# A change to a kernel

A Trainium2 kernel in raw Bass. Each change is traced through the code before it is run; then its result is given, and at the end why.

## The inputs

From the reference program:

~~~python
D_MODEL = 1024
BATCH = 1
SEQ = 512
DEPTH = 1
EPS = 1e-6
ATTN_GROUPS = ((128, 1), (512, 4), (2048, 16))
N_GROUPS = 3
HEADS_PER_GROUP = 8
HEAD_DIM = 64
ATTN_WIDTH = HEADS_PER_GROUP * HEAD_DIM
N_ATTN_HEADS = N_GROUPS * HEADS_PER_GROUP
ATTN_QKV_COLS = N_GROUPS * 3 * ATTN_WIDTH
NUM_BUCKETS = 32
REL_MAX_DISTANCE = 1024
NEG_INF = -1e30
HG_HEADS = 8
HG_DK = D_MODEL // HG_HEADS
HG_DV = D_MODEL // HG_HEADS
HG_WIDTH = HG_HEADS * HG_DV
HG_CHUNK = 32
SPLIT_SIZES = (ATTN_QKV_COLS, ATTN_WIDTH, HG_WIDTH, HG_WIDTH, HG_WIDTH, HG_WIDTH, HG_WIDTH, D_MODEL, D_MODEL)
IN_COLS = ATTN_QKV_COLS + ATTN_WIDTH + 5 * HG_WIDTH + 2 * D_MODEL
DEPTH_2 = 2
GRID_W = 64
CTX_LEN = 256
ROPE_BASE = 10000.0
Q_BLOCK = 128
MLA_HEADS = D_MODEL // 128
MLA_NOPE = 64
MLA_ROPE = 32
MLA_QK = MLA_NOPE + MLA_ROPE
MLA_V = 64
Q_LORA = 3 * D_MODEL // 8
KV_LORA = D_MODEL // 4
MLA_IN = Q_LORA + KV_LORA + MLA_ROPE
CONV_CH = D_MODEL // 2
CONV_K = 31
EVEN_IN = MLA_IN + 2 * CONV_CH
def setup_inputs(seed=0):
    out = dict(first_inputs(seed))
    for name, value in second_inputs(seed + 1).items():
        if name != "x":
            out[name + "_2"] = value
    return out
def setup_inputs(seed=0):
    import zlib
    import numpy as np
    out = dict(_drawn_inputs(seed))
    spreads = {}
    factors = {'norm_w': 3.387,
     'q_norm_w': 8.0,
     'k_norm_w': 8.0,
     'rel_bias': 3.243,
     'lb_fwd': 2.718,
     'lb_bwd': 2.696,
     'hg_norm_w': 6.39,
     'ada_b_2': 3.071,
     'norm1_g_2': 4.514,
     'norm2_g_2': 3.748,
     'mla_q_norm_2': 8.0,
     'mla_w_uq_2': 3.321,
     'mla_kv_norm_2': 8.0,
     'mla_q_g_2': 8.0,
     'mla_k_g_2': 8.0,
     'cv_dw_b_2': 8.0,
     'cv_ln_g_2': 6.342,
     'cv_ln_b_2': 27.902,
     'rw_w2_2': 7.208,
     'rw_a2_2': 3.444,
     'rw_k_k_2': 200.0,
     'rw_k_a_2': 30.043,
     'rw_r_k_2': 3.926,
     'rw_gn_g_2': 64.0,
     'rw_gn_b_2': 200.0,
     'na_q_g_2': 21.482,
     'na_k_g_2': 22.069,
     'na_rpb_2': 25.338,
     'rw_a0_2': 3.941}
    for name, (base, spread) in spreads.items():
        noise = np.random.default_rng([zlib.crc32(name.encode()), seed]).standard_normal(out[name].shape)
        drawn = base * np.exp(spread * noise) if base else spread * noise
        out[name] = jnp.asarray(drawn.astype(out[name].dtype))
    for name, factor in factors.items():
        out[name] = (out[name] * factor).astype(out[name].dtype)
    return out
~~~

## The kernel

This version passes the check below. Parts that the changes do not touch are left out, as marked.

~~~python
from contextlib import ExitStack, contextmanager
import math
import numpy as np
import concourse.bass as bass
from concourse import mybir
F32 = mybir.dt.float32
I32 = mybir.dt.int32
U32 = mybir.dt.uint32
ALU = mybir.AluOpType
ACT = mybir.ActivationFunctionType
AX = mybir.AxisListType
P = 128
D = 1024
KT = D // P
SEQ = 512
CTX = 256
NT = SEQ // P
NC = CTX // P
NX = NT + NC
ALLTOK = SEQ + CTX
# ... lines 21 to 25 left out
NG = len(GROUPS)
AH = 8
HD = 64
AW = AH * HD
# ... lines 30 to 35 left out
OFF_Q = OFF_GA + AW
# ... lines 37 to 45 left out
MLA_IN = QL + KVL + ROPE
CONV_CH, CONV_K = D // 2, 31
GRID_W = 64
RH, RN = 8, 64
RD = RH * RN
LORA = 64
RW_IN = 3 * RD + 4 * LORA + 128
NA_H, NA_D, WIN_H, WIN_W = 8, 64, 8, 16
NE = 16
CAP_X = 2 * SEQ // NE
CAP_C = 2 * CTX // NE
class Signal:
    def __init__(self, nc, name):
        self.sem = nc.alloc_semaphore(name)
        self.n = 0
    def one(self):
        self.n += 1
        return 1
    def sixteen(self):
        self.n += 16
        return 16
class Core:
# ... lines 68 to 70 left out
        self.step = Signal(nc, f"step_done_{side}")
        self.landed = Signal(nc, f"data_landed_{side}")
        self.stored = Signal(nc, f"data_stored_{side}")
# ... lines 74 to 76 left out
        self.link_v = Signal(nc, f"vector_link_{side}")
        self.weights = [Signal(nc, f"weights_landed_{i}_{side}") for i in range(2)]
        self.other = None
        self.ident = None
# ... lines 81 to 86 left out
    def settle(self, eng):
        eng.wait_ge(self.step.sem, self.step.n)
        eng.wait_ge(self.landed.sem, self.landed.n)
        eng.wait_ge(self.stored.sem, self.stored.n)
# ... lines 91 to 104 stand in the diff
        q.wait_ge(self.landed.sem, self.landed.n)
        q.wait_ge(self.emptied_v.sem, self.emptied_v.n)
        q.wait_ge(self.emptied_s.sem, self.emptied_s.n)
        q.dma_start(dst, src, allow_slow_non_contiguous=True).then_inc(self.stored.sem, self.stored.sixteen())
    @contextmanager
    def scope(self):
        with ExitStack() as es:
            def sb(name, shape, dt=F32, side=None):
                self.names += 1
                return es.enter_context(self.nc.sbuf_tensor(f"{name}_{self.side[0]}{self.names}", list(shape), dt,
                                                            side=side or self.side))
            yield sb
# ... lines 117 to 123 left out
        for eng in (nc.sync, nc.vector, nc.scalar):
# ... lines 125 to 128 left out
        for eng in (nc.sync, nc.tensor, nc.vector, nc.scalar):
# ... lines 130 to 143 left out
def linked(eng, sig, ins):
    ins.then_inc(sig.sem, sig.one())
    eng.wait_ge(sig.sem, sig.n)
def bc(ap, n):
    return bass.AP(ap.tensor, ap.offset, [list(x) for x in ap.ap] + [[0, n]])
def mid(ap, n):
    a = [list(x) for x in ap.ap]
# ... lines 151 to 162 stand in the diff
    f0, g0 = core.filled.n, len(core.emptied_by)
    v, s = core.emptied_v.n, core.emptied_s.n
# ... lines 165 to 172 left out
    arrived = {}
    for c, (slot, sem, count) in enumerate(early):
        arrived[first_of(c)] = (sem, count)
        core.slot_free[slot] = f0 + last_of(c) + 1
    for c in range(len(early), chunks):
# ... lines 178 to 180 left out
        for ins in load(sp, c, core.ring[slot]):
            ins.then_inc(core.weights[slot].sem, core.weights[slot].sixteen())
# ... lines 183 to 193 stand in the diff
            pe.wait_ge(*arrived[i])
        if g0 + i >= nb:
# ... lines 196 to 233 left out
    cols = src.shape[-1]
# ... lines 235 to 239 left out
    early = []
# ... lines 241 to 244 left out
        landed = core.weights[slot]
# ... lines 246 to 249 left out
def dense(core, xT, kt, tokens, w, c0, ncols, take, transposed=False, who=None, width=512, ready=True, tiles=None,
# ... lines 251 to 286 left out
    def load(sp, c, slot):
        n = min(width, ncols - c * width)
        return [weight_load(slot[:, :kt, :n], w, kt, c0 + c * width, n)(sp)]
    products(core, len(groups), fill, taken, who or turns, chunks, load,
             lambda c: last[c], lambda c: first[c], ready, early, between)
def transposes(core, jobs, ident, who=None):
    def fill(pe, i, bank):
        off = 0
        for src in jobs[i][1]:
            p, f = src.shape[0], src.shape[1]
            ins = pe.transpose(bank[:f, off:off + p], src, ident[:p, :p])
            off += p
        return ins
    def take(eng, i, bank):
        dst, srcs = jobs[i][0], jobs[i][1]
        f, total = srcs[0].shape[1], sum(s.shape[0] for s in srcs)
        src = bank[:f, :total]
        if len(dst.shape) == 3:
            src = src.rearrange("p (a b) -> p a b", b=dst.shape[2])
        if len(dst.shape) == 4:
            src = src.rearrange("p (a b c) -> p a b c", b=dst.shape[2], c=dst.shape[3])
        return copy(core, eng, dst, src)
# ... lines 309 to 316 stand in the diff
    dve.wait_ge(step.sem, step.n)
    dve.reciprocal(ss, ss).then_inc(step.sem, step.one())
# ... lines 319 to 335 stand in the diff
            act.activation(out[:, t], x[:, t], ACT.Copy, scale=ss[:, t:t + 1]).then_inc(step.sem, step.one())
def rms_heads_by_stages(core, x, heads, n, gain, scale=1.0):
    dve, act = core.nc.vector, core.nc.scalar
    step, landed, stored = core.step, core.landed, core.stored
    with core.scope() as sb:
        sq = sb("squares", [P, heads, n])
        ss = sb("square_sums", [P, heads])
# ... lines 343 to 346 left out
        dve.tensor_reduce(ss[:, :], sq[:, :, :], AX.X, ALU.add).then_inc(step.sem, step.one())
        dve.wait_ge(step.sem, step.n)
        dve.tensor_scalar(ss[:, :], ss[:, :], 1.0 / n, EPS, ALU.mult, ALU.add).then_inc(step.sem, step.one())
        act.wait_ge(step.sem, step.n)
        act.activation(ss[:, :], ss[:, :], ACT.Sqrt).then_inc(step.sem, step.one())
        yield True
        dve.wait_ge(step.sem, step.n)
        dve.reciprocal(ss[:, :], ss[:, :]).then_inc(step.sem, step.one())
        if scale != 1.0:
            dve.wait_ge(step.sem, step.n)
            dve.tensor_scalar(ss[:, :], ss[:, :], scale, None, ALU.mult).then_inc(step.sem, step.one())
        dve.wait_ge(step.sem, step.n)
        if gain is not None:
            dve.wait_ge(core.landed.sem, core.landed.n)
        dve.tensor_tensor(x, x, bc(ss[:, :], n), ALU.mult).then_inc(step.sem, step.one())
        if gain is not None:
            dve.wait_ge(step.sem, step.n)
            dve.tensor_tensor(x, x, mid(gain, heads), ALU.mult).then_inc(step.sem, step.one())
def rms_heads(core, x, heads, n, gain, scale=1.0):
# ... lines 366 to 369 left out
    step, landed, stored = core.step, core.landed, core.stored
# ... lines 371 to 391 left out
COLS = (slice(0, 256), slice(256, 384), slice(384, 512))
# ... lines 393 to 400 left out
    for g, (window, dil) in enumerate(GROUPS):
# ... lines 402 to 413 left out
    tri = np.zeros((2, 3, P, P), f)
    for d in range(2):
        a, b = (s, t) if d == 0 else (t, s)
        tri[d, 0] = same & (a <= b)
        tri[d, 1] = same & (a > b)
        tri[d, 2] = same & (a < b)
# ... lines 420 to 453 left out
def transpose_tokens(core, x, xT, nt, ident):
    kt = x.shape[2] // P
    jobs = []
# ... lines 457 to 461 left out
def first_norm(core, I, C, X, x_landed, h, hT):
    nc = core.nc
    dve, act = nc.vector, nc.scalar
    step = core.step
    with core.scope() as sb:
        w = sb("norm_w", [P, D])
        ss = sb("square_sums", [P, NT])
        junk = sb("squares", [P, D])
        load_rows(core, w[:, :], I["norm_w"], 0, D)
        for t in range(NT):
# ... lines 472 to 477 stand in the diff
            dve.wait_ge(x_landed[t].sem, x_landed[t].n)
            dve.scalar_tensor_tensor(out=h[:, t], in0=X[:, t], scalar=ss[:, t:t + 1], in1=w[:, :],
                                     op0=ALU.mult, op1=ALU.mult).then_inc(step.sem, step.one())
        scaled = step.n - NT
        core.nc.tensor.wait_ge(core.landed.sem, core.landed.n)
# ... lines 483 to 492 left out
def first_attention(core, I, C, X, x_landed, hT, ya, scratch):
    nc = core.nc
    dve, act = nc.vector, nc.scalar
    step, landed, stored = core.step, core.landed, core.stored
# ... lines 497 to 507 left out
            gain = sb("gain", [P, NG, HD])
# ... lines 509 to 673 left out
        src, dst = t_bank[n % 2], pT[:, h % 2, t, :]
# ... lines 675 to 714 left out
    for eng in (pe, dve, act):
# ... lines 716 to 729 left out
    for eng in (pe, dve, act, nc.sync):
# ... lines 731 to 736 left out
    step = core.step
# ... lines 738 to 740 left out
    pair = sb("pair_rows", [AH, PAIRS, P])
# ... lines 742 to 746 left out
        src, g = (top, den)[i // NG], i % NG
# ... lines 748 to 751 left out
        dst = (m, w)[i // NG][:, i % NG, :]
# ... lines 753 to 795 left out
    step = core.step
# ... lines 797 to 812 left out
    step = core.step
    top = sb("top", [P, 2, D])
    for d, src in enumerate((I["lb_fwd"], I["lb_bwd"])):
# ... lines 816 to 837 left out
    step = core.step
# ... lines 839 to 846 left out
        tri = sb("sums_in_chunk", [P, 2, 2, P])
# ... lines 848 to 978 left out
    landed, copied = core.weights[1], core.emptied_s
    summed, stored = Signal(nc, "gate_summed"), Signal(nc, "gate_stored")
# ... lines 981 to 1013 left out
    step, landed, stored = core.step, core.landed, core.stored
    with core.scope() as sb:
        hT = sb("hT", [P, KT, SEQ])
# ... lines 1017 to 1031 left out
    step, landed = core.step, core.landed
# ... lines 1033 to 1036 left out
        w = sb("gain", [P, 1])
# ... lines 1038 to 1048 left out
        early = []
# ... lines 1050 to 1068 left out
        dve.tensor_copy(spread[:, :, :], bc(C["ident"][:HH, :HH], P)).then_inc(shifted.sem, shifted.one())
# ... lines 1070 to 1100 left out
        for gate, signal in ((zb, zb_landed), (za, za_landed)):
# ... lines 1102 to 1117 left out
        for eng in (act, dve):
            eng.wait_ge(context_landed.sem, context_landed.n)
SH1, SC1, G1, SH2, SC2, G2 = range(6)
MOD = 6 * D
def modulation(core, I, C, mod_dram):
    nc = core.nc
    sp, pe, dve, act = nc.sync, nc.tensor, nc.vector, nc.scalar
    step, emptied, landed = core.step, core.emptied_v, core.weights[0]
    TILES, STRIP = 4, P // 4
# ... lines 1127 to 1129 left out
    with core.scope() as sb:
        rows = sb("conditions", [2 * KT, P])
# ... lines 1132 to 1148 left out
        def load(i):
            block, k = i // KT, i % KT
            if i:
                sp.wait_ge(used.sem, i)
            sp.dma_start(slot[:, :], dram(I["ada_w_2"][block // per], k * P * MOD + block % per * W, [[MOD, P], [1, W]])) \
                .then_inc(landed.sem, landed.sixteen())
            if k == 0:
                if block:
                    sp.wait_ge(kept.sem, kept.n)
                for q in range(TILES):
                    sp.dma_start(mod[q * STRIP:q * STRIP + 2, :],
                                 dram(I["ada_b_2"], block * W + q * BANK, [[0, 2], [1, BANK]])) \
                        .then_inc(biases.sem, biases.sixteen())
        load(0)
        for i in range(blocks * KT):
            yield True
            block, k = i // KT, i % KT
            pe.wait_ge(landed.sem, landed.n)
# ... lines 1167 to 1172 left out
            if k == KT - 1:
# ... lines 1174 to 1180 left out
                for q in range(TILES):
                    sp.dma_start(mod_dram[block // per, :, block % per * W + q * BANK:block % per * W + (q + 1) * BANK],
                                 mod[q * STRIP:q * STRIP + 2, :]) \
                        .then_inc(kept.sem, kept.sixteen())
# ... lines 1185 to 1187 left out
def modulation_columns(core, I, C, mod_dram):
    dve, step = core.nc.vector, core.step
    cols, scales = C["cols"], C["scales"]
    with core.scope() as sb:
        rows = sb("mod_rows", [2 * 6 * KT, 2, P])
        g = sb("norm_gains", [P, 2, 2, KT])
        for layer in range(2):
# ... lines 1195 to 1202 stand in the diff
                linked(dve, core.link_v, dve.tensor_scalar(scales[:, layer, j], cols[:, layer, :, sc, :], 1.0, None, ALU.add))
                dve.tensor_tensor(scales[:, layer, j], scales[:, layer, j], mid(g[:, layer, j, :], 2), ALU.mult) \
                    .then_inc(step.sem, step.one())
def modulated(core, xn, hT, scale, cols, sh, ident, nx=NX, by_columns=False):
    jobs = []
# ... lines 1208 to 1216 left out
    def take(eng, i, bank):
        k, w, a, b = jobs[i]
        dst, src = hT[:, k, a * P:b * P], bank[:, :(b - a) * P]
        if by_columns and w == 0:
            dst = dst.rearrange("p (c r) -> p r c", c=GRID_W)
            src = src.rearrange("p (r c) -> p r c", c=GRID_W)
# ... lines 1223 to 1229 stand in the diff
def gated_output(core, catT, w, X, mod_dram, layer, tokens, ss, g, early):
    dve, act = core.nc.vector, core.nc.scalar
    step, link = core.step, core.link_v
    nt = tokens // P
    with core.scope() as sb:
# ... lines 1235 to 1243 left out
        dense(core, catT, KT, tokens, w, 0, D, take, who=lambda i: "v", ready=False, early=early)
        for t in range(nt):
# ... lines 1246 to 1252 stand in the diff
    parts = [(0, 0, NT, CAP_X)] + ([(1, NT, NX, CAP_C)] if nx > NT else [])
# ... lines 1254 to 1267 stand in the diff
                    ins = pe.matmul(bank[:, :NE], hT[:, k, t * P:t * P + P], router[:, k, :],
                                    start=k == 0, stop=k == KT - 1)
# ... lines 1270 to 1309 left out
        for w, a, b, cap in parts:
            with core.scope() as sb2:
# ... lines 1312 to 1315 left out
                rows = sb2("expert_rows", [P, n // P, D])
                core.load(num[:, :], dram(sel_dram, w * NE * CAP_X, [[1, P], [P, n // P]]))
# ... lines 1318 to 1323 stand in the diff
                        out=rows[:, q, :], out_offset=None, in_=normed[w],
                        in_offset=bass.IndirectOffsetOnAxis(ap=idx[:, q:q + 1], axis=0)) \
                        .then_inc(gathered[q // 4].sem, gathered[q // 4].sixteen())
# ... lines 1327 to 1343 left out
def experts_in_strips(core, I, C, X, layer, mod_dram, sel_dram, xs, sums, ring, sem):
    nc = core.nc
    STRIP = P // 4
    HALF = D // 2
    pairs = [(h, g) for h in range(2) for g in range(3)]
# ... lines 1349 to 1355 left out
    plan, uses, after = [], 0, {}
# ... lines 1357 to 1530 left out
        for signal in scattered:
# ... lines 1532 to 1535 left out
def experts_in_tiles(core, I, C, layer, mod_dram, sel_dram, xs, sums, ring, sem):
# ... lines 1537 to 1552 left out
    with core.scope() as sb:
# ... lines 1554 to 1562 left out
        with nc.Block() as block:
# ... lines 1564 to 1623 left out
            def _(act):
# ... lines 1625 to 1631 left out
                for e in range(NE):
# ... lines 1633 to 1635 left out
                    if e >= 2:
                        act.wait_ge(used.sem, place["w2", e - 2] + 1)
                    act.copy(hidT[:, e % 2, :], core.bank[4][:, :]).then_inc(copied.sem, copied.one())
            @block.vector
            def _(dve):
# ... lines 1641 to 1650 left out
                for m in range(2):
                    dve.tensor_scalar(num[m * S:m * S + S, :], num[m * S:m * S + S, :], 2.0, float(m), ALU.mult, ALU.add) \
                        .then_inc(core.link_v.sem, core.link_v.one())
                dve.wait_ge(core.link_v.sem, core.link_v.n)
                dve.tensor_copy(idx[:, :], num[:, :]).then_inc(numbered.sem, numbered.one())
                for e in range(NE):
                    if e + 1 < NE:
                        hidden(e + 1)
                    dve.wait_ge(used.sem, place["w2", e] + 1)
# ... lines 1660 to 1665 left out
            def _(pool):
                core.settle(pool)
                pool.wait_ge(numbered.sem, 1)
                for e in range(NE):
# ... lines 1670 to 1672 left out
                    pool.indirect_dma_start(
                        out=half_rows, out_offset=bass.IndirectOffsetOnAxis(ap=idx[:, e:e + 1], axis=0),
                        in_=ys[:, e % 2, :], in_offset=None, compute_op=ALU.add) \
                        .then_inc(scattered.sem, scattered.sixteen())
        for eng in (nc.sync, nc.vector):
            eng.wait_ge(scattered.sem, scattered.n)
AHEAD, SLOTS, DEEP = 4, 8, KT // 2
def half_matrix(I, name, layer, e, half):
# ... lines 1681 to 1687 stand in the diff
        sem = [Signal(nc, f"expert_weights_{layer}_{r}") for r in range(SLOTS)]
        first = [("moe_w1_2", 0), ("moe_w3_2", 0), ("moe_w1_2", 1), ("moe_w3_2", 1)]
        if nx == NT:
            first = [first[0], first[2], first[1], first[3]]
        def ahead():
# ... lines 1693 to 1699 stand in the diff
        else:
            experts_in_tiles(core, I, C, layer, mod_dram, sel_dram, xs, sums, ring, sem)
CONV_CT = CONV_CH // P
# ... lines 1703 to 1706 left out
def conformer_inputs(core, I, C, hT, h, taps, cols):
    nc = core.nc
    dve, act = nc.vector, nc.scalar
    step = core.step
# ... lines 1711 to 1713 left out
    with core.scope() as sb:
        rows = sb("tap_rows", [CONV_K, CONV_CH])
# ... lines 1716 to 1736 left out
    step, link = core.step, core.link_v
# ... lines 1738 to 1788 left out
        for eng in (pe, dve):
# ... lines 1790 to 1825 left out
    step, landed, stored = core.step, core.landed, core.stored
# ... lines 1827 to 1840 left out
def attend(core, sb, name, units, width, per_head=0, head=None):
# ... lines 1842 to 1864 left out
        for j, (_, jobs, _) in enumerate(parts):
# ... lines 1866 to 1951 left out
    for eng in (pe, dve, act):
# ... lines 1953 to 1964 left out
    for eng in (pe, dve, act, nc.sync):
# ... lines 1966 to 1975 left out
    step = core.step
# ... lines 1977 to 2049 left out
    step, landed, stored = core.step, core.landed, core.stored
# ... lines 2051 to 2073 left out
def even_layer(core, I, C, X, mod_dram, ss):
    nc = core.nc
    with core.scope() as sb:
        catT = sb("mixedT", [P, KT, ALLTOK])
        um = sb("latent_input", [P, NX, MLA_IN])
        padded = sb("padded", [P, CONV_CT, CONV_WIDE])
        taps = sb("taps", [P, CONV_CT, CONV_K])
        norm = sb("ln_and_bias", [P, 3, CONV_CT])
        with core.weight_ring(512):
            early = prefetch(core, KT, I["ev_w_in_2"][0], 0, MLA_IN)
            with core.scope() as sb3:
# ... lines 2085 to 2090 stand in the diff
                dense(core, hT, KT, ALLTOK, I["ev_w_in_2"][0], 0, MLA_IN,
                      lambda e, tt, col, n, ps: copy(core, e, um[:, tt, col:col + n], ps), ready=False, early=early)
                conformer_inputs(core, I, C, hT, padded[:, :, :], taps[:, :, :], norm[:, :, :])
        rows = um[:, 0:4, :].rearrange("p t n -> p (t n)")[:, 0:2 * D].rearrange("p (w n) -> p w n", w=2)
        w = I["ev_w_out_2"][0]
        @contextmanager
        def output():
            with core.weight_ring(256):
                gate_rows(core, mod_dram, 0, rows)
                early = prefetch(core, KT, w, 0, D)
# ... lines 2101 to 2104 left out
RCT = RD // P
LT_W, LT_A, LT_G = 3 * RCT, 3 * RCT + 1, 3 * RCT + 2
U_TILES = RW_IN // P
# ... lines 2108 to 2111 left out
NCH = P // CH
def at_tile(t):
# ... lines 2114 to 2122 stand in the diff
    step, link = core.step, core.link_v
    shifted, squared, rooted = (Signal(nc, f"rwkv_{n}") for n in ("tiles_shifted", "keys_squared", "keys_rooted"))
    SPANS = ((0, SEQ), (SEQ, U_WIDE))
    WIDE = 8
    with core.scope() as sb:
# ... lines 2128 to 2136 left out
        def tiles(first, n, free):
# ... lines 2138 to 2144 left out
            dense(core, hT, KT, ALLTOK, I["od_w_in_2"][0], first * P, n * P, take, transposed=True, width=256,
                  who=lambda i: "s", early=early if first == RCT else ())
# ... lines 2147 to 2158 left out
        act.wait_ge(core.landed.sem, core.landed.n)
# ... lines 2160 to 2172 left out
        sums = core.emptied_v.n
# ... lines 2174 to 2182 left out
        normed = step.n
# ... lines 2184 to 2200 left out
        products(core, len(spans), fill, take, ready=True)
def batched(core, jobs):
    def fill(pe, i, bank):
        dst, lhs, rhs, add = jobs[i // 2]
# ... lines 2205 to 2209 left out
        dst, lhs, rhs, add = jobs[i // 2]
        s = slice(i % 2 * 4, i % 2 * 4 + 4)
        src = bank[:, :].rearrange("p (m n) -> p m n", n=P)
# ... lines 2213 to 2229 left out
        for dst, mask in jobs[i][2]:
# ... lines 2231 to 2234 left out
def rwkv_direction(core, d, C, U, kkT, vnat, ups, cols, consts, mats, Y):
    nc = core.nc
    dve, act = nc.vector, nc.scalar
    step, landed, stored = core.step, core.landed, core.stored
    w2, a2, w0, a0c = ups
    col = cols
    masks, tri, one_pair = consts
# ... lines 2242 to 2251 left out
    for rnd, tt in enumerate(([4, 5, 0, 1, 2, 3], [5, 4, 3, 2, 1, 0])[d]):
# ... lines 2253 to 2321 left out
        dve.tensor_tensor(Q, B, mid(C["ident"][:, :], RH), ALU.add).then_inc(step.sem, step.one())
# ... lines 2323 to 2410 left out
        def take(e, i, bank):
            y = Y[:, :, tt * P:tt * P + P]
            src = bank[:, :].rearrange("p (c n) -> p c n", n=P)
            if i:
                linked(e, core.link_v, e.tensor_tensor(L[:, :, :], src, U[:, 2 * RCT:3 * RCT, cs], ALU.mult))
                e.wait_ge(core.emptied_v.sem, core.emptied_v.n)
                return e.tensor_tensor(y, y, L[:, :, :], ALU.add)
# ... lines 2418 to 2424 stand in the diff
    w2 = sb("decay_up", [P, RD])
    a2 = sb("rate_up", [P, RD])
    w0 = sb("decay_base", [P, 2, RD])
    a0c = sb("rate_base", [P, 2, RCT])
# ... lines 2429 to 2456 stand in the diff
    dve, act = nc.vector, nc.scalar
    step, landed, stored = core.step, core.landed, core.stored
# ... lines 2459 to 2477 left out
    step = core.step
# ... lines 2479 to 2516 left out
def neighbourhood(core, I, C, hT, outT, early, normed, beside_inputs, output):
    nc = core.nc
    sp, dve, act = nc.sync, nc.vector, nc.scalar
    step = core.step
# ... lines 2521 to 2523 left out
    with core.scope() as sb:
        v = sb("v_and_one", [P, len(V0) + NC, NA_H, NA_D + 1])
        qT = sb("qT_among_zeros", [P, NA_H, SEQ])
        kTt = sb("kT", [P, NA_H // 2, ALLTOK])
# ... lines 2528 to 2549 stand in the diff
            with core.scope() as sb2:
                x = [sb2("q", [P, NT, W]), sb2("k", [P, NX, W])]
                def project(j):
                    dense(core, hT, KT, x[j].shape[1] * P, w, c0 + j * W, W,
                          lambda e, tt, col, n, ps: copy(core, e, x[j][:, tt, :], ps), who=by_scalar, ready=j > 0,
                          early=early[j:j + 1], between=between)
# ... lines 2556 to 2571 left out
                dense(core, hT, KT, ALLTOK, w, c0 + 2 * W, W,
                      lambda e, tt, col, n, ps: copy(core, e, v[:ps.shape[0], tt, :, 0:NA_D],
                                                     ps.rearrange("p (h n) -> p h n", n=NA_D)),
                      who=by_scalar, tiles=[(lambda k, a=a, b=b: hT[:, k, a:b]) for a, b in spans], between=between)
# ... lines 2576 to 2581 left out
        with output():
            with core.scope() as sb2:
# ... lines 2584 to 2610 left out
                with core.scope() as sb3:
                    attend(core, sb3, "neighbourhood", units, LOCAL + CTX, NT, head)
# ... lines 2613 to 2649 stand in the diff
            def output():
                with core.scope() as sb3:
                    rows = sb3("gate_rows", [P, 1, D])
                    gate_rows(core, mod_dram, 1, rows)
                    early = prefetch(core, KT, I["od_w_out_2"][0], 0, D)
                    yield
# ... lines 2656 to 2662 stand in the diff
def program(nc, I, out):
    core = Core(nc, [nc.alloc_psum_tensor(f"bank{i}", [P, BANK], F32) for i in range(8)])
    core.other = Core(nc, [], "right")
    mod_dram = nc.dram_tensor("modulation", (2, 2, MOD), F32).ap()
    sel_dram = nc.dram_tensor("selection", (4, NE * CAP_X), F32).ap()
    bias_dram = nc.dram_tensor("bias_of_distance", (AH, REL_N), F32).ap()
    spill = nc.dram_tensor("rows_spilled", (P, NX, D), F32).ap()
    attention_dram = nc.dram_tensor("attention_outT", (P, KT, SEQ), F32).ap()
    gates_dram = [nc.dram_tensor(f"gate_{j}", (P, KT, SEQ), F32).ap() for j in range(3)]
    ident = nc.alloc_sbuf_tensor("identity", [P, P], F32)
# ... lines 2673 to 2679 stand in the diff
        nc.sync.dma_start(X[:, t, :], I["x"][0, t * P:t * P + P, :]).then_inc(x_landed[t].sem, x_landed[t].sixteen())
    core.load(ident[:, :], I["ident"])
    core.ident = ident
    first_block(core, I, C, X, x_landed, bias_dram, attention_dram, gates_dram, mod_dram)
    even_layer(core, I, C, X, mod_dram, ss)
# ... lines 2685 to 2691 stand in the diff
    i = np.arange(P)
    j = np.arange(2 * P)
    rows = j[None] % 8 - i[:, None] % 8 + WIN_H - 1
    cols = [np.clip(j[None] // 8 - shift - i[:, None] // 8 + WIN_W - 1, 0, 2 * WIN_W - 2) for shift in (8, 8, 16)]
# ... lines 2696 to 2700 left out
    arrays, I = {}, {}
# ... lines 2702 to 2707 left out
        I[name] = nc.dram_tensor(f"in_{name}", a.shape, mybir.dt.from_np(a.dtype), kind="ExternalInput").ap()
# ... lines 2709 to 2712 left out
~~~

## The check

Each version is built for the chip and then run in the instruction-level simulator with its race detector on. The run must end, and the outputs must be finite and agree with the reference within bounds. A version can fail by a data race, a semaphore race, a deadlock, NaN or inf, wrong values, a read of memory that it has not written, or a refusal by the build. The simulator fills memory that was never written with NaN and refuses most reads of bytes that still belong to an earlier tile.

## Change 1, to the kernel above

~~~diff
--- before.py
+++ after.py
@@ -91,14 +91,15 @@
         eng.wait_ge(self.filled.sem, self.filled.n)
         eng.wait_ge(self.emptied_v.sem, self.emptied_v.n)
         eng.wait_ge(self.emptied_s.sem, self.emptied_s.n)
-    def load(self, dst, src):
+    def load(self, dst, src, signal=None):
         q = self.nc.sync
         q.wait_ge(self.step.sem, self.step.n)
         q.wait_ge(self.stored.sem, self.stored.n)
         q.wait_ge(self.filled.sem, self.filled.n)
         q.wait_ge(self.emptied_v.sem, self.emptied_v.n)
         q.wait_ge(self.emptied_s.sem, self.emptied_s.n)
-        q.dma_start(dst, src, allow_slow_non_contiguous=True).then_inc(self.landed.sem, self.landed.sixteen())
+        signal = signal or self.landed
+        q.dma_start(dst, src, allow_slow_non_contiguous=True).then_inc(signal.sem, signal.sixteen())
     def store(self, dst, src):
         q = self.nc.sync
         q.wait_ge(self.step.sem, self.step.n)
@@ -151,12 +152,12 @@
     return bass.AP(ap.tensor, ap.offset, [a[0], [0, n]] + a[1:])
 def dram(ap, offset, pattern):
     return bass.AP(ap.tensor, ap.offset + offset, [list(x) for x in pattern])
-def load_rows(core, dst, src, offset, n):
-    core.load(dst, dram(src, offset, [[0, P], [1, n]]))
-def load_columns(core, dst, src, offset, tiles):
-    core.load(dst, dram(src, offset, [[1, P], [P, tiles]]))
+def load_rows(core, dst, src, offset, n, signal=None):
+    core.load(dst, dram(src, offset, [[0, P], [1, n]]), signal)
+def load_columns(core, dst, src, offset, tiles, signal=None):
+    core.load(dst, dram(src, offset, [[1, P], [P, tiles]]), signal)
 def products(core, n, fill, take, who=None, chunks=0, load=None, last_of=None, first_of=None, ready=False, early=(),
-             between=None):
+             between=None, settled=False):
     who = who or (lambda i: "v")
     nc = core.nc
     sp, pe, dve, act = nc.sync, nc.tensor, nc.vector, nc.scalar
@@ -183,11 +184,11 @@
         arrived[first_of(c)] = (core.weights[slot].sem, core.weights[slot].n)
         core.slot_free[slot] = f0 + last_of(c) + 1
         core.chunk += 1
-    if not ready:
+    if not ready and not settled:
         core.settle(pe)
-    if any(who(i) == "v" for i in range(n)):
+    if any(who(i) == "v" for i in range(n)) and not settled:
         core.settle(dve)
-    if any(who(i) == "s" for i in range(n)):
+    if any(who(i) == "s" for i in range(n)) and not settled:
         core.settle(act)
     for i in range(n):
         if i in arrived:
@@ -309,8 +310,8 @@
     products(core, len(jobs), fill, take, who or turns)
 def rstd_of(core, ss, n, eps):
     dve, act = core.nc.vector, core.nc.scalar
-    step, landed, stored = core.step, core.landed, core.stored
-    core.settle(dve)
+    step = core.step
+    dve.wait_ge(step.sem, step.n)
     dve.tensor_scalar(ss, ss, 1.0 / n, eps, ALU.mult, ALU.add).then_inc(step.sem, step.one())
     act.wait_ge(step.sem, step.n)
     act.activation(ss, ss, ACT.Sqrt).then_inc(step.sem, step.one())
@@ -319,17 +320,21 @@
 def squares_of_rows(core, sb, x, nt, n, ss):
     act, step = core.nc.scalar, core.step
     junk = sb("squares", [P, n])
-    core.settle(act)
     for t in range(nt):
         act.activation(junk[:, :], x[:, t], ACT.Square, accum_out=ss[:, t:t + 1]).then_inc(step.sem, step.one())
         act.wait_ge(step.sem, step.n)
 def rms_tokens(core, x, out, nt, n, ss, eps=EPS):
-    dve, act = core.nc.vector, core.nc.scalar
     step = core.step
     rstd_of(core, ss, n, eps)
-    dve.wait_ge(step.sem, step.n)
-    act.wait_ge(step.sem, step.n)
+    core.nc.vector.wait_ge(step.sem, step.n)
+    core.nc.scalar.wait_ge(step.sem, step.n)
+    scaled_tokens(core, x, out, nt, ss)
+def scaled_tokens(core, x, out, nt, ss, arrived=()):
+    dve, act, step = core.nc.vector, core.nc.scalar, core.step
     for t in range(nt):
+        eng = dve if t % 2 == 0 else act
+        if arrived:
+            eng.wait_ge(arrived[t].sem, arrived[t].n)
         if t % 2 == 0:
             dve.tensor_scalar(out[:, t], x[:, t], ss[:, t:t + 1], None, ALU.mult).then_inc(step.sem, step.one())
         else:
@@ -472,6 +477,7 @@
             act.wait_ge(x_landed[t].sem, x_landed[t].n)
             act.activation(junk[:, :], X[:, t], ACT.Square, accum_out=ss[:, t:t + 1]).then_inc(step.sem, step.one())
             act.wait_ge(step.sem, step.n)
+        core.settle(dve)
         rstd_of(core, ss[:, :], D, EPS)
         dve.wait_ge(step.sem, step.n)
         for t in range(NT):
@@ -1195,8 +1201,11 @@
             core.load(rows[:, layer, :], mod_dram[layer].rearrange("w (j p) -> (w j) p", p=P))
             for j, name in enumerate(("norm1_g_2", "norm2_g_2")):
                 load_columns(core, g[:, layer, j, :], I[name], layer * D, KT)
-        transposes(core, [(cols[:, layer].rearrange("p w j k -> p (w j k)"), [rows[:, layer, :]]) for layer in range(2)],
-                   C["ident"])
+        taps = C["taps"]
+        tap_rows = sb("tap_rows", [SHIFT_K, RW_IN])
+        core.load(tap_rows[:, :], I["rw_shift_w_2"][0])
+        transposes(core, [(cols[:, layer].rearrange("p w j k -> p (w j k)"), [rows[:, layer, :]]) for layer in range(2)]
+                   + [(taps[:, :, :].rearrange("p c k -> p (c k)"), [tap_rows[:, c * P:c * P + P] for c in range(U_TILES)])], C["ident"])
         core.settle(dve)
         for layer in range(2):
             for j, sc in enumerate((SC1, SC2)):
@@ -1223,7 +1232,8 @@
         if eng is core.nc.scalar:
             return eng.activation(dst, src, ACT.Identity, bias=cols[:, w, sh, k:k + 1], scale=scale[:, w, k:k + 1])
         return eng.tensor_scalar(dst, src, scale[:, w, k:k + 1], cols[:, w, sh, k:k + 1], ALU.mult, ALU.add)
-    products(core, len(jobs), fill, take, lambda i: "v" if i // (2 if nx > NT else 1) % 2 == 0 else "s")
+    core.nc.tensor.wait_ge(core.step.sem, core.step.n)
+    products(core, len(jobs), fill, take, lambda i: "v" if i // (2 if nx > NT else 1) % 2 == 0 else "s", settled=True)
 def gate_rows(core, mod_dram, layer, g):
     for which in range(g.shape[1]):
         load_rows(core, g[:, which, :], mod_dram, (layer * 2 + which) * MOD + G1 * D, D)
@@ -1246,7 +1256,7 @@
             act.wait_ge(core.emptied_v.sem, base + (D // core.ring[0].shape[2] - 1) * nt + t + 1)
             act.activation(junk[:, :], X[:, t], ACT.Square, accum_out=ss[:, t:t + 1]).then_inc(step.sem, step.one())
             act.wait_ge(step.sem, step.n)
-def route(core, I, C, X, layer, nx, cols, sel_dram, xs, normed, ahead, ss):
+def route(core, I, C, X, layer, nx, cols, sel_dram, xs, sums, normed, rows_stored, normed_stored, ahead, ss):
     nc = core.nc
     dve, act = nc.vector, nc.scalar
     step, landed, stored = core.step, core.landed, core.stored
@@ -1254,14 +1264,20 @@
     scale = C["scales"][:, layer, 1]
     with core.scope() as sb:
         xn = sb("normed", [P, nx, D])
+        router = sb("router", [P, KT, NE])
+        for eng in (nc.tensor, dve, act):
+            core.settle(eng)
+        core.load(router[:, :, :], I["moe_router_2"][layer].rearrange("(k p) e -> p k e", p=P))
         rms_tokens(core, X, xn, nx, D, ss[:, 0:nx])
+        nc.sync.wait_ge(step.sem, step.n)
         for w, a, b, _ in parts:
-            core.store(normed[w].rearrange("(t p) d -> p t d", p=P), xn[:, a:b, :])
+            nc.sync.dma_start(normed[w].rearrange("(t p) d -> p t d", p=P), xn[:, a:b, :]) \
+                .then_inc(normed_stored.sem, normed_stored.sixteen())
+        nc.sync.dma_start(sums.rearrange("(t p) d -> p t d", p=P), X[:, 0:nx, :]) \
+            .then_inc(rows_stored.sem, rows_stored.sixteen())
         logits = sb("affinity", [P, nx, NE])
         with core.scope() as sb2:
             hT = sb2("hT", [P, KT, nx * P])
-            router = sb2("router", [P, KT, NE])
-            core.load(router[:, :, :], I["moe_router_2"][layer].rearrange("(k p) e -> p k e", p=P))
             modulated(core, xn, hT, scale, cols, SH2, C["ident"], nx)
             def fill(pe, t, bank):
                 for k in range(KT):
@@ -1318,6 +1334,7 @@
                 core.settle(dve)
                 dve.tensor_copy(idx[:, :], num[:, :]).then_inc(step.sem, step.one())
                 core.settle(pool)
+                pool.wait_ge(normed_stored.sem, normed_stored.n)
                 gathered = [Signal(nc, f"rows_gathered_{layer}_{w}_{c}") for c in range(per)]
                 for q in range(n // P):
                     pool.indirect_dma_start(
@@ -1681,7 +1698,7 @@
     return dram(I[name][layer, e], half * DEEP * P * D, [[D, P], [P * D, DEEP], [1, D]])
 def feed_forward(core, I, C, X, layer, nx, mod_dram, sel_dram, sums, normed, ss):
     nc = core.nc
-    core.store(sums.rearrange("(t p) d -> p t d", p=P), X[:, 0:nx, :])
+    rows_stored, normed_stored = (Signal(nc, f"{n}_stored_{layer}") for n in ("rows", "normed_rows"))
     with core.scope() as sb:
         xs = sb("expert_tokensT", [P, KT, NE, CAP_X + (CAP_C if nx > NT else 0)])
         ring = [sb("expert_weights", [P, DEEP, D]) for _ in range(AHEAD)]
@@ -1693,7 +1710,11 @@
             for r, (name, half) in enumerate(first):
                 nc.sync.dma_start(ring[r][:, :, :], half_matrix(I, name, layer, 0, half)) \
                     .then_inc(sem[r].sem, sem[r].sixteen())
-        route(core, I, C, X, layer, nx, C["cols"][:, layer], sel_dram, xs, normed, ahead, ss)
+        route(core, I, C, X, layer, nx, C["cols"][:, layer], sel_dram, xs, sums, normed, rows_stored,
+              normed_stored, ahead, ss)
+        for eng in (nc.sync, nc.tensor, nc.vector, nc.scalar, nc.gpsimd):
+            eng.wait_ge(rows_stored.sem, rows_stored.n)
+            eng.wait_ge(normed_stored.sem, normed_stored.n)
         ring += [sb("expert_weights", [P, DEEP, D]) for _ in range(SLOTS - AHEAD)]
         if nx > NT:
             experts_in_strips(core, I, C, X, layer, mod_dram, sel_dram, xs, sums, ring, sem)
@@ -2085,6 +2106,8 @@
                 hT = sb3("hT", [P, KT, ALLTOK])
                 with core.scope() as sb4:
                     xn = sb4("normed", [P, NX, D])
+                    for eng in (nc.tensor, nc.vector, nc.scalar):
+                        core.settle(eng)
                     squares_of_rows(core, sb4, X, NX, D, ss)
                     rms_tokens(core, X, xn, NX, D, ss)
                     modulated(core, xn, hT, C["scales"][:, 0, 0], C["cols"][:, 0], SH1, C["ident"])
@@ -2114,9 +2137,6 @@
     return t * P if t < NT else CTX_AT + (t - NT) * P
 SHIFT_K = 3
 COL_A0, COL_KK, COL_KA, COL_RK, COL_GG, COL_GB = 0, 2, 3, 4, 5, 6
-def pair_selectors(core, I, C, pairs, select):
-    core.load(pairs[:, :, :], I["pair_rows"])
-    transposes(core, [(select[:, :, :].rearrange("p c h -> p (c h)"), [pairs[:, c, :] for c in range(RCT)])], C["ident"])
 def rwkv_inputs(core, I, C, hT, U, kkT, vnat, col, taps, pairs, select, early):
     nc = core.nc
     pe, dve, act = nc.tensor, nc.vector, nc.scalar
@@ -2418,7 +2438,7 @@
             return e.tensor_copy(y, src)
         products(core, 2, fill, take)
         yield True
-def rwkv_constants(core, I, C, sb, col, taps, pairs, select):
+def rwkv_constants(core, I, C, sb, col, landed):
     nc = core.nc
     dve = nc.vector
     step = core.step
@@ -2429,28 +2449,21 @@
     masks = sb("masks", [P, 2, 4, P])
     tri = sb("sums_in_chunk", [P, 2, 2, P])
     one_pair = sb("identity_and_zero", [P, 2, RCT, RN])
-    core.load(w2[:, :], I["rw_w2_2"][0].rearrange("d r c -> (d r) c"))
-    core.load(a2[:, :], I["rw_a2_2"][0].rearrange("d r c -> (d r) c"))
+    core.load(w2[:, :], I["rw_w2_2"][0].rearrange("d r c -> (d r) c"), landed)
+    core.load(a2[:, :], I["rw_a2_2"][0].rearrange("d r c -> (d r) c"), landed)
     for d in range(2):
-        load_rows(core, w0[:, d, :], I["rw_w0_2"], d * RD, RD)
-        load_columns(core, a0c[:, d, :], I["rw_a0_2"], d * RD, RCT)
+        load_rows(core, w0[:, d, :], I["rw_w0_2"], d * RD, RD, landed)
+        load_columns(core, a0c[:, d, :], I["rw_a0_2"], d * RD, RCT, landed)
         for kind in range(2):
-            core.load(tri[:, d, kind, :], I["tri"][d, 2 * kind])
-    core.load(masks[:, :, :, :], I["masks_f"].rearrange("d k s t -> s d k t"))
+            core.load(tri[:, d, kind, :], I["tri"][d, 2 * kind], landed)
+    core.load(masks[:, :, :, :], I["masks_f"].rearrange("d k s t -> s d k t"), landed)
     for j, name in ((COL_KK, "rw_k_k_2"), (COL_KA, "rw_k_a_2"), (COL_RK, "rw_r_k_2"),
                     (COL_GG, "rw_gn_g_2"), (COL_GB, "rw_gn_b_2")):
-        load_columns(core, col[:, j, :], I[name], 0, RCT)
-    core.settle(dve)
+        load_columns(core, col[:, j, :], I[name], 0, RCT, landed)
     dve.memset(one_pair[:, :, :, :], 0.0).then_inc(step.sem, step.one())
     dve.wait_ge(step.sem, step.n)
     dve.tensor_tensor(one_pair[:, 0, :, :], mid(C["ident"][:, 0:RN], RCT),
                        mid(C["ident"][:, RN:P], RCT), ALU.add).then_inc(step.sem, step.one())
-    pair_selectors(core, I, C, pairs, select)
-    with core.scope() as sb2:
-        rows = sb2("tap_rows", [SHIFT_K, RW_IN])
-        core.load(rows[:, :], I["rw_shift_w_2"][0])
-        transposes(core, [(taps[:, :, :].rearrange("p c k -> p (c k)"),
-                           [rows[:, c * P:c * P + P] for c in range(U_TILES)])], C["ident"])
     return (w2, a2, w0, a0c), (masks, tri, one_pair)
 def rwkv(core, I, C, U, kkT, vnat, col, consts, room, Y, Y_b):
     nc = core.nc
@@ -2528,22 +2541,24 @@
         gain = sb("gain", [P, 2, NA_D])
         bias = sb("bias", [P, 2, 3, LOCAL + CTX])
         window = sb("window", [P, 3, LOCAL])
-        load_rows(core, gain[:, 0, :], I["na_q_g_2"], 0, NA_D)
-        load_rows(core, gain[:, 1, :], I["na_k_g_2"], 0, NA_D)
-        core.load(window[:, :, :], I["na_window"].rearrange("e p n -> p e n"))
+        gain_landed = Signal(nc, "window_gain_landed")
+        load_rows(core, gain[:, 0, :], I["na_q_g_2"], 0, NA_D, gain_landed)
+        load_rows(core, gain[:, 1, :], I["na_k_g_2"], 0, NA_D, gain_landed)
+        core.load(window[:, :, :], I["na_window"].rearrange("e p n -> p e n"), gain_landed)
         def load_bias(h):
             sp.dma_start(bias[:, h % 2, :, 0:LOCAL], I["na_bias"][h].rearrange("e p n -> p e n")) \
                 .then_inc(bias_landed[h % 2].sem, bias_landed[h % 2].sixteen())
-        core.settle(dve)
+        load_bias(0)
+        load_bias(1)
         dve.memset(bias[:, :, :, LOCAL:], 0.0).then_inc(step.sem, step.one())
         dve.memset(v[:, :, :, NA_D:], 1.0).then_inc(step.sem, step.one())
         for c in range(NA_H // 2):
             dve.memset(qT[NA_D:, 2 * c, :], 0.0).then_inc(step.sem, step.one())
             dve.memset(qT[:NA_D, 2 * c + 1, :], 0.0).then_inc(step.sem, step.one())
+        normed(hT)
+        for eng in (nc.tensor, dve, act):
+            eng.wait_ge(gain_landed.sem, gain_landed.n)
         dve.tensor_tensor(gain[:, 0, :], gain[:, 0, :], gain[:, 1, :], ALU.mult).then_inc(step.sem, step.one())
-        load_bias(0)
-        load_bias(1)
-        normed(hT, True)
         def inputs(between):
             by_scalar = lambda i: "s"
             w, c0 = I["od_w_in_2"][0], RW_IN
@@ -2613,37 +2628,52 @@
                 jobs = [(outT[:, c, :].rearrange("p (r c) -> p c r", c=GRID_W),
                          [o[:, t, c * P:c * P + P] for t in range(NT)]) for c in range(W // P)]
                 transposes(core, jobs, C["ident"])
-def odd_layer(core, I, C, X, mod_dram, spill, ss):
+def odd_layer(core, I, C, X, mod_dram, sums, ss):
     nc = core.nc
     act = nc.scalar
-    def normed(hT, by_columns=False):
+    def normed(hT, by_columns=False, arrived=()):
         with core.scope() as sb3:
             xn = sb3("normed", [P, NX, D])
-            squares_of_rows(core, sb3, X, NX, D, ss)
-            rms_tokens(core, X, xn, NX, D, ss)
+            if arrived:
+                scaled_tokens(core, X, xn, NX, ss, arrived)
+            else:
+                squares_of_rows(core, sb3, X, NX, D, ss)
+                rms_tokens(core, X, xn, NX, D, ss)
             modulated(core, xn, hT, C["scales"][:, 1, 0], C["cols"][:, 1], SH1, C["ident"], by_columns=by_columns)
     with core.scope() as sb:
         catT = sb("mixedT", [P, KT, SEQ])
         col = sb("columns", [P, 7, RCT])
         gate = sb("gate_inputsT", [P, SEQ])
+        taps = C["taps"]
         pairs, select = sb("pair_rows", [RH, RCT, P]), sb("pair_columns", [P, RCT, RH])
         with core.scope() as sb2:
             U = sb2("inputsT", [P, U_TILES, U_WIDE])
             kkT = sb2("kkT", [P, RCT, U_WIDE])
             vnat = sb2("values", [P, NX, RD])
-            taps = sb2("taps", [P, U_TILES, SHIFT_K])
-            consts = rwkv_constants(core, I, C, sb2, col, taps, pairs, select)
+            constants = Signal(nc, "rwkv_constants_landed")
+            for eng in (nc.tensor, nc.vector, act):
+                core.settle(eng)
+            consts = rwkv_constants(core, I, C, sb2, col, constants)
+            core.load(pairs[:, :, :], I["pair_rows"], constants)
             with core.scope() as sb3:
                 hT = sb3("hT", [P, KT, ALLTOK])
                 with core.weight_ring(256):
                     early = prefetch(core, KT, I["od_w_in_2"][0], RD, RD)
                     normed(hT)
-                    core.store(spill, X[:, :, :])
+                    for eng in (nc.tensor, nc.vector, act):
+                        eng.wait_ge(constants.sem, constants.n)
+                    transposes(core, [(select[:, :, :].rearrange("p c h -> p (c h)"), [pairs[:, c, :] for c in range(RCT)])],
+                               C["ident"])
                     rwkv_inputs(core, I, C, hT, U, kkT, vnat, col, taps, pairs, select, early)
             core.settle(act)
             act.copy(gate[:, :], U[:, LT_G, 0:SEQ]).then_inc(core.step.sem, core.step.one())
             rwkv(core, I, C, U, kkT, vnat, col, consts, X, catT[:, 0:4, :], catT[:, 4:8, :])
-        core.load(X[:, :, :], spill)
+        for eng in (nc.sync, nc.tensor, nc.vector, act):
+            core.settle(eng)
+        back = [Signal(nc, f"rows_back_{i}") for i in range(2)]
+        for i in range(2):
+            nc.sync.dma_start(X[:, 3 * i:3 * i + 3, :], sums.rearrange("(t p) d -> p t d", p=P)[:, 3 * i:3 * i + 3, :]) \
+                .then_inc(back[i].sem, back[i].sixteen())
         with core.weight_ring(512):
             early = [chunk for j in range(2) for chunk in prefetch(core, KT, I["od_w_in_2"][0], RW_IN + j * BANK, BANK)]
             @contextmanager
@@ -2656,7 +2686,8 @@
                     gated_output(core, catT, I["od_w_out_2"][0], X, mod_dram, 1, SEQ, ss, rows, early)
             with core.scope() as sb2:
                 hT = sb2("hT", [P, KT, ALLTOK])
-                neighbourhood(core, I, C, hT, catT[:, 4:8, :], early, normed,
+                neighbourhood(core, I, C, hT, catT[:, 4:8, :], early,
+                              lambda h: normed(h, True, [back[t // 3] for t in range(NX)]),
                               lambda other: rwkv_outputs(other, I, C, col, pairs, select, gate, catT[:, 0:4, :],
                                                          catT[:, 4:8, :]),
                               output)
@@ -2673,7 +2704,8 @@
     ones = nc.alloc_sbuf_tensor("ones", [P, 2, P], F32)
     X = nc.alloc_sbuf_tensor("rows", [P, NX, D], F32)
     C = {"ident": ident, "ones": ones, "cols": nc.alloc_sbuf_tensor("mod_columns", [P, 2, 2, 6, KT], F32),
-         "scales": nc.alloc_sbuf_tensor("norm_scales", [P, 2, 2, 2, KT], F32)}
+         "scales": nc.alloc_sbuf_tensor("norm_scales", [P, 2, 2, 2, KT], F32),
+         "taps": nc.alloc_sbuf_tensor("taps", [P, U_TILES, SHIFT_K], F32)}
     ss = nc.alloc_sbuf_tensor("sums_of_squares", [P, NX], F32)[:, :]
     x_landed = [Signal(nc, f"rows_landed_{t}") for t in range(NT)]
     for t in range(NT):
@@ -2685,7 +2717,7 @@
     sums = nc.dram_tensor("row_sums", (ALLTOK, D), F32).ap()
     normed = [nc.dram_tensor(name, (rows, D), F32).ap() for name, rows in (("normed_rows", SEQ), ("normed_context", CTX))]
     feed_forward(core, I, C, X, 0, NX, mod_dram, sel_dram, sums, normed, ss)
-    odd_layer(core, I, C, X, mod_dram, spill, ss)
+    odd_layer(core, I, C, X, mod_dram, sums, ss)
     feed_forward(core, I, C, X, 1, NT, mod_dram, sel_dram, out[0], normed, ss)
     nc.sync.wait_ge(core.stored.sem, core.stored.n)
 def window_biases(rpb):
~~~

### Trace

1. Hunks in order.
- `Core.load`, `load_rows` and `load_columns` take an optional signal. `products` takes `settled`, which skips the settles of PE, DVE and ACT.
- `rstd_of` waits only for `step`. `squares_of_rows` loses `core.settle(act)`. `scaled_tokens` is split out, with per-tile `arrived` waits. `first_norm` gains a `settle(dve)`.
- `modulation_columns` loads `tap_rows` [3, 1920] and transposes it into `C["taps"]`. `modulated` makes PE wait for `step` and passes `settled=True`.
- `route` settles three engines, loads `router` early, and stores `xn` and X with their own signals. Pool waits for `normed_stored`.
- `feed_forward` drops its first store and makes five engines wait after `route`. `even_layer` settles three engines before the norm.
- `rwkv_constants` loads onto `landed` (the new `constants` signal), drops `core.settle(dve)` and drops its transposes.
- `neighbourhood` has `gain_landed`, earlier bias loads and no first settle.
- `odd_layer` restores X from `sums` in halves, reuses `ss`, and waits for `constants` after `normed(hT)`. `program` adds `taps`.

2. Taps. RW_IN = 3*512 + 4*64 + 128 = 1920, so U_TILES = 15. Each source is [3, 128], and the transpose fills `bank[:128, off:off+3]`. Fifteen of them fill 45 columns, and `taps[:, :, :].rearrange(...)` is [128, 45]. Loads to `tap_rows` go on `core.landed`, and `transposes` does not pass `settled`, so PE settles first. The shapes agree and the bytes are written before use. `tap_rows` takes 7680 bytes per partition, but the caller's live tiles are left out, so no total can be formed.

3. Route. Does `xn` leave before it is complete? After `rms_tokens`, `nc.sync.wait_ge(step.sem, step.n)` covers every DVE and ACT tile. X is covered by the router load, whose `load` waits for `emptied_v` and `emptied_s` on the same queue. In layer 0 two stores bring `normed_stored` to 32, and in layer 1 one store brings its own signal to 16. Pool waits for the full count before the gather. The Trainium skill's DMA page says only the full count means that the data landed, and that is what is awaited. `xn` stays allocated in the outer scope, and the five-engine wait precedes `ring +=`. This closes.

4. Modulated with `settled=True`. All callers have settled PE, DVE and ACT before: `route`, `even_layer`, and `odd_layer` at its start and again before the second use. PE then waits for `step`, which counts the writes of `xn`. The destination hT has no tenant newer than those settles. Closed.

5. Neighbourhood. X returns as tiles 0-2 on `back[0]` and 3-5 on `back[1]`. `scaled_tokens` waits for `arrived[t]` on the engine that reads tile t: DVE for 0, 2, 4 and ACT for 1, 3, 5. `ss` still holds reciprocals from the first norm of this layer, and the printed `rwkv` call does not receive it. Bias DMA writes columns 0:LOCAL and the memset writes LOCAL onward, so they are disjoint. `gain` and `window` are awaited before the product. DVE memsets and ACT scalings both raise `step`, but no printed line waits for a middle value between them; PE waits for the total. Closed. Whether X equals `sums` at entry rests on unseen lines of `experts_in_strips`; layer 1 passes `out[0]` as `sums`, which fits natural row order.

6. Constants. Are `w2`, `tri`, `masks`, `col` and `pairs` read early? Only `one_pair` is computed in `rwkv_constants`, from ident. PE, DVE and ACT wait for `constants.n` before the pair transposes and `rwkv_inputs`. The data side closes.

7. The count of `step` in the same place. Let S be the value at the three settles in `odd_layer`. On DVE the order is: `memset(one_pair)` raises to S+1; `dve.wait_ge(step.sem, step.n)` waits for S+1; `tensor_tensor(one_pair ...)` raises to S+2. On SP, `core.load(pairs...)` first waits for `step` >= S+2. On ACT the next printed instruction after its settle at S is `act.activation(junk, x[:, 0], ACT.Square, ...)` in `squares_of_rows`, with its own `then_inc(step.sem, 1)`.

8. Does anything hold ACT until DVE has raised `step` twice? The old `squares_of_rows` opened with `core.settle(act)`, which at that point in issue order waited for S+2 and more. It is removed. Its replacement in `odd_layer` stands before `rwkv_constants`, so it waits for S only. `prefetch` loads on SP. The body of `weight_ring` is left out; a wait by ACT there cannot be read off and is not assumed. In `even_layer` the replacement stands directly before the squares, so no DVE step work lies between.

9. Running it by hand. ACT starts square 0 as soon as `step` is S. DVE starts the memset at the same point. If the square completes first, `step` is S+1 by ACT, and DVE's wait for S+1 passes with the memset unfinished. The `tensor_tensor` then rewrites `one_pair[:, 0]` while the memset is outstanding. If the memset completes and then the square, `step` is S+2, and SP's wait for S+2 passes although `tensor_tensor` has not completed. Both waits can be met by different increments from engines that nothing orders. The Trainium skill's overview says the engines are independent processors that synchronise only through semaphores, so program text gives no order here.

10. Later trips. ACT's wait after square 0 is for S+3, which needs both DVE increments and its own. Squares 1 to 5 are chained, up to S+8. DVE's wait in `rstd_of` is for S+8. Only square 0 is loose, but that is enough for two ambiguous waits. In `route`, the squares are not rerun, and `rstd_of` alternates DVE and ACT with a wait at each turn, so that place holds.

11. Weighing. The routing stores, the returned rows and the private load signals close on printed waits. Callers of `rstd_of` in left-out lines and the total space remain unseen. The open place is the first norm of `odd_layer`: an unordered ACT increment of `step` beside DVE's wait for S+1 and SP's wait for S+2. The ambiguity on the semaphore comes before any data conflict it could cause. The forecast is a semaphore race, unless the unseen ring entry makes ACT wait.

Verdict before the run: it fails with a semaphore race (chance of passing: 27 in 100).

### Result

The version failed with a semaphore race.

~~~text
SemaphoreRace: DVE (I-14701) waits for semaphore $100 step_done_left >= 279, which can be met by Activation (I-14718) (incremented it to 279) and also by DVE (I-14699) (incremented it to 280): on hardware the wait may pass after either.
~~~

## Trying a fix

Steps 8 and 9 found it: I-14701 is the DVE wait after the `one_pair` memset, I-14699 that memset, and I-14718 square 0 on Activation. Either increment can meet 279. `squares_of_rows` must wait for `step` at its head, which also protects SP's wait.

~~~diff
--- before.py
+++ after.py
@@ -321,4 +321,5 @@
     act, step = core.nc.scalar, core.step
     junk = sb("squares", [P, n])
+    act.wait_ge(step.sem, step.n)
     for t in range(nt):
         act.activation(junk[:, :], x[:, t], ACT.Square, accum_out=ss[:, t:t + 1]).then_inc(step.sem, step.one())
~~~

ACT now waits for both DVE increments before square 0 raises `step`. Its increment is therefore ordered after everything that DVE's wait and the `pairs` load's wait count. No space or count changes, and DVE never depends on ACT there, so no cycle arises. In `even_layer` the wait repeats a settle. The risk is a second fault in the later norm, routing or left-out lines, which this early stop may have hidden. Chance of passing: 82 in 100.

The patched version passed the check.

The run confirms that ordering square 0 after both DVE increments clears the fault and uncovers no second one; it was not on a chip. The patch cures it and gives up only the overlap of square 0 with the two `one_pair` writes. In `even_layer` the new wait is redundant. The same wait in `odd_layer`, directly before `normed(hT)`, would serve without touching that caller.

## Why change 1 failed

The rule behind the message: an increment that a wait does not count, but that could meet it in place of one it counts, must be ordered after that wait or after the increments that the wait counted. Square 0 was ordered after neither. In the kernel before change 1 the same memset and wait stood in `rwkv_constants`, protected because ACT settled on the later `step.n` before its first square.

Chip harm is unclear. The wait guards two DVE writes to `one_pair[:, 0]`; the add reads only `ident`. The Trainium skill's VectorE page describes a pipeline drain between DVE ops and measures stale same-engine reads. The run does not show whether these two writes could land in the wrong order on a chip.

The trace in hindsight. The forecast was right. Steps 7 to 9 decided it, and they hold. Step 8 left open whether `weight_ring` makes ACT wait; the result shows that nothing there orders the square with the memset. The second ambiguous wait, SP's for S+2 before the `pairs` load, follows from the code but was not reported. In the patched version ACT raises `step` only after the increments which that wait counts, so it is safe too. Step 5 rested on left-out lines for X equalling `sums`; the patched version, which keeps that restore, supports it in the simulator.

To carry over. When a settle is removed or moved earlier, list the increments issued after its new place on each shared semaphore, and check that a second engine freed by the change cannot meet a wait meant for the first engine's increment.
